# A change to a kernel

A Trainium2 kernel in Tile for eight cores. Each change is traced through the code before it is run; then its result is given, and at the end why.

## The inputs

From the reference program:

~~~python
D_MODEL = 2048
BATCH = 1
SEQ = 512
DEPTH = 1
MIX_WIDTH = D_MODEL
HG_DK = 128
HG_DV = 128
HG_HEADS = (MIX_WIDTH // 2) // HG_DV
HG_K = HG_HEADS * HG_DK
HG_V = HG_HEADS * HG_DV
GDN_DK = 128
GDN_DV = 128
GDN_HEADS = (MIX_WIDTH - HG_V) // GDN_DV
GDN_K = GDN_HEADS * GDN_DK
GDN_V = GDN_HEADS * GDN_DV
CONV_W = 4
CHUNK = 64
D_FF = 4 * D_MODEL
N_DIR = 2
EPS = 1e-6
IN_SPLITS = (HG_K, HG_K, HG_K, HG_V, HG_V,
             GDN_K, GDN_K, GDN_V, GDN_V,
             N_DIR * GDN_HEADS, N_DIR * GDN_HEADS)
IN_COLS = sum(IN_SPLITS)
kernel_name = "hymba_style_hgrn2_gated_deltanet_encoder_layer"
_first_inputs = setup_float32
_narrow_inputs = setup_float32
~~~

The reference program's inputs, by name, type and shape, before any split over the cores:

~~~text
x: bfloat16 [1, 512, 2048]
norm1_w: bfloat16 [1, 2048]
w_in: bfloat16 [1, 2048, 9248]
hg_lb_logits_fwd: bfloat16 [2, 1024]
hg_lb_logits_bwd: bfloat16 [2, 1024]
hg_norm_w: bfloat16 [1, 128]
gdn_conv_w: bfloat16 [1, 4, 3072]
gdn_a_log: bfloat16 [1, 2, 8]
gdn_dt_bias: bfloat16 [1, 2, 8]
gdn_norm_w: bfloat16 [1, 128]
w_out: bfloat16 [1, 2048, 2048]
norm2_w: bfloat16 [1, 2048]
w_mlp_in: bfloat16 [1, 2048, 8192]
w_mlp_out: bfloat16 [1, 8192, 2048]
final_norm_w: bfloat16 [2048]
~~~

## The kernel

This version passes the check below. Parts that the changes do not touch are left out, as marked.

~~~python
from contextlib import ExitStack
import numpy as np
import ml_dtypes
import concourse.bass as bass
import concourse.tile as tile
from concourse import mybir
ALL8 = ("core_a", "core_b", "hbm")
GROUPS = [list(range(8))]
BF = mybir.dt.bfloat16
F32 = mybir.dt.float32
U8 = mybir.dt.uint8
ACT = mybir.ActivationFunctionType
ALU = mybir.AluOpType
P, T, D, KT = 128, 512, 2048, 16
EPS = 1e-6
S_HQ, S_HFF, S_HFB, S_HI, S_HG, S_GQ, S_GK, S_GV, S_GZ = range(9)
def input_shard_spec():
    return {
        "hg_lb_logits_fwd": (None, ALL8),
        "hg_lb_logits_bwd": (None, ALL8),
        "gdn_a_log": (None, None, ALL8),
        "gdn_dt_bias": (None, None, ALL8),
        "x": (None, ("core_a", "core_b"), None),
        "norm1_w": (None, "hbm"),
        "norm2_w": (None, ALL8),
        "w_out": (None, None, ALL8),
        "w_mlp_in": (None, None, ALL8),
        "w_mlp_out": (None, None, ALL8),
        "final_norm_w": (ALL8,),
    }
def _const_bf():
    return np.eye(P).astype(ml_dtypes.bfloat16)
def _const_u8():
    r = np.arange(P)
    parts = []
    for l in range(7):
        sz = 1 << l
        cols = np.arange(P).reshape(-1, 2, sz)
        for kind in range(2):
            c = cols[:, 0 if kind == 0 else 1, :].reshape(-1)
            want = 1 if kind == 0 else 0
            m = ((r[:, None] // (2 * sz)) == (c[None, :] // (2 * sz))) & (((r[:, None] // sz) % 2) == want)
            parts.append(m)
    s, t = r[:, None], r[None, :]
    parts.append(s <= t)
    parts.append(s >= t)
    return np.concatenate(parts, 1).astype(np.uint8)
def kernel(tc, ins, outs):
    nc = tc.nc
    out = outs[0]
    V, S, G, PE = nc.vector, nc.scalar, nc.gpsimd, nc.tensor
    cbf_np, cu_np = _const_bf(), _const_u8()
    cbf_d = nc.inline_tensor(cbf_np, name="cbf_tab")
    cu_d = nc.inline_tensor(cu_np, name="cu_tab")
    pid_v = nc.vector.partition_id()
    with ExitStack() as top:
        wp = top.enter_context(tc.sbuf_pool(name="wp", bufs=1))
        cp = top.enter_context(tc.sbuf_pool(name="cp", bufs=1))
        pp = top.enter_context(tc.psum_pool(name="pp", bufs=1))
        ph1 = ExitStack()
        winp = top.enter_context(tc.sbuf_pool(name="winp", bufs=1))
        cq = ph1.enter_context(tc.sbuf_pool(name="cq", bufs=1))
        xst = ExitStack()
        xp = xst.enter_context(tc.sbuf_pool(name="xp", bufs=1))
        NB = {"s": 3, "h": 2, "a": 1}
        def psg(name, shape=(P, 512), dt=F32, tag="s"):
            return pp.tile(list(shape), dt, name=name, tag=tag, bufs=NB[tag])
        def psm(name, shape=(P, 512), dt=F32):
            return pp.tile(list(shape), dt, name=name, tag="mm", bufs=2)
        x = ins["x"]
        rows = cq.tile([64, P], BF, name="rows")
        cbf = cp.tile([P, cbf_np.shape[1]], BF, name="cbf")
        G.dma_start(out=cbf[:], in_=cbf_d[:, :])
        S.dma_start(out=rows[0:8, :], in_=ins["norm1_w"][0, :].rearrange("(a b) -> a b", b=P))
        S.preload_act_table_set("natural_log_exp_and_others")
        xq = winp.tile([P, 2, 1024], BF, name="xq", tag="whg")
        for f in range(2):
            nc.sync.dma_start(out=xq[:, f, :], in_=x[0, :, f * 1024:f * 1024 + 1024])
        pid = nc.sync.partition_id()
        ident = cbf[:, 0:128]
        w_in = ins["w_in"]
        wst = {}
        EV = KT * 256 + 32
        pair = {}
        def load_into(t_, si):
            wst[si] = t_
            nc.sync.dma_start(out=t_, in_=w_in[0, :, bass.ds(pid * P + si * 1024, P)].rearrange("(k p) c -> p k c", p=P))
        def load_stream(si):
            n_ = len(wst)
            if n_ % 2 == 0:
                pair[0] = winp.tile([P, EV], BF, name=f"wpair{n_ // 2}", tag=f"pair{n_ // 2}")
            load_into(pair[0][:, (n_ % 2) * 2048:(n_ % 2) * 2048 + 2048].rearrange("p (k c) -> p k c", c=P), si)
        load_stream(S_GK)
        wba = winp.tile([P, KT, 32], BF, name="wba", tag="wba")
        scal = cq.tile([P, 4], BF, name="scal")
        rows2 = cq.tile([32, P], BF, name="rows2")
        for s_ in (1, 0, 2):
            nc.sync.dma_start(out=rows2[4 * s_:4 + 4 * s_, :], in_=ins["gdn_conv_w"][0, :, bass.ds(pid * P + s_ * 1024, P)])
        nc.sync.dma_start(out=wba[:], in_=w_in[0, :, 9216:9248].rearrange("(k p) c -> p k c", p=P))
        nc.sync.dma_start(out=scal[:, 0:2], in_=ins["gdn_a_log"][0].rearrange("d h -> h d").partition_broadcast(P))
        nc.sync.dma_start(out=scal[:, 2:4], in_=ins["gdn_dt_bias"][0].rearrange("d h -> h d").partition_broadcast(P))
        cu = cq.tile([P, cu_np.shape[1]], U8, name="cu")
        nc.sync.dma_start(out=cu[:], in_=cu_d[:, :])
        G.dma_start(out=rows2[12:14, :], in_=ins["norm2_w"][0, :].rearrange("(a b) -> a b", b=P))
        G.dma_start(out=rows2[14:15, :], in_=ins["hg_norm_w"][:, :])
        G.dma_start(out=rows2[15:16, :], in_=ins["gdn_norm_w"][:, :])
        G.dma_start(out=rows2[16:18, :], in_=ins["hg_lb_logits_fwd"][:, :])
        G.dma_start(out=rows2[18:20, :], in_=ins["hg_lb_logits_bwd"][:, :])
        mk = cq.tile([P, 3, 2, P], BF, name="mk")
        tri, ntri, neg = [[mk[:, a, d, :] for d in range(2)] for a in range(3)]
        epsc = cp.tile([P, 2], F32, name="epsc")
        V.memset(epsc[:, 0:1], EPS)
        V.memset(epsc[:, 1:2], 128 * EPS)
        ones1 = cq.tile([P, P], BF, name="ones1")
        V.memset(ones1[:], 1.0)
        ones128 = cq.tile([P, P], BF, name="ones128")
        V.memset(ones128[:], 128.0)
        onesm = cp.tile([P, P], BF, name="onesm")
        V.memset(onesm[:], 1.0 / 128)
        zer = cq.tile([P, P], BF, name="zer")
        V.memset(zer[:], 0.0)
        rsF = cq.tile([P, T], BF, name="rsF")
        V.memset(rsF[:], 1.0)
        V.memset(rsF[:].rearrange("p (n c) -> p n c", c=128)[:, :, 0:1], 0.0)
        rsB = cq.tile([P, T], BF, name="rsB")
        V.memset(rsB[:], 1.0)
        V.memset(rsB[:].rearrange("p (n c) -> p n c", c=128)[:, :, 127:128], 0.0)
        def zero_bank(ap_):
            PE.matmul(ap_, zer[:], zer[:].unsqueeze(1).broadcast_to([P, 4, P]), start=True, stop=False, skip_group_check=True)
        hts = [winp.tile([P, 4, 2, 4, P], BF, name=f"ht{a}", tag=f"ht{a}") for a in range(2)]
        KA = [f * 8 + 2 * b + j for b in range(4) for j in range(2) for f in range(2)]
        KO = KA[::-1]
        def hk(kt):
            return hts[(kt % 8) // 4][:, :, kt // 8, kt % 4, :]
        xown8 = cp.tile([P, 8, 256], BF, name="xown8")
        cum = cq.tile([P, 14, 4, 64], U8, name="cum")
        ss1 = cp.tile([P, 4], F32, name="ss1")
        rstd1 = cp.tile([P, 1], F32, name="rstd1")
        junk = xp.tile([P, 1024], BF, name="junk")
        junk2 = xp.tile([P, 1024], BF, name="junk2")
        xs = xp.tile([P, 1024], BF, name="xs")
        vhg = winp.tile([P, 4, P], BF, name="vhg")
        bg = winp.tile([P, 4, 4], F32, name="bg")
        hs = [xp.tile([P, 2, P], BF, name=f"hs{b}") for b in range(4)]
        bgp = psg("bgp", (P, 4, 32), tag="h")
        def bg_mm(a):
            for tt in range(4):
                for kt in KA[4 * a:4 * a + 4]:
                    PE.matmul(bgp[:, tt, :], hk(kt)[:, tt, :], wba[:, kt, :], start=a + tt == 0 and kt == KA[0], stop=kt == KA[-1], skip_group_check=True)
        ET_ = mybir.EngineType
        with tc.collective(replica_groups=GROUPS, shared_outs=[hts[0][:], hts[1][:], xown8[:]], sems=5) as cc, \
                tc.manual_schedule(engines={ET_.PE, ET_.DVE, ET_.Activation, ET_.SP}):
            for q_ in range(2):
                sl = slice(q_ * 512, q_ * 512 + 512)
                S.activation(junk[:, sl], xq[:, q_, 0:512], ACT.Square, accum_out=ss1[:, q_:q_ + 1])
                V.scalar_tensor_tensor(out=junk2[:, sl], in0=xq[:, q_, 512:1024], scalar=1.0, in1=xq[:, q_, 512:1024],
                                       op0=ALU.mult, op1=ALU.mult, accum_out=ss1[:, 2 + q_:3 + q_])
            V.tensor_tensor(out=ss1[:, 0:1], in0=ss1[:, 0:1], in1=ss1[:, 2:3], op=ALU.add)
            V.scalar_tensor_tensor(out=ss1[:, 0:1], in0=ss1[:, 1:2], scalar=ss1[:, 0:1], in1=ss1[:, 3:4], op0=ALU.add, op1=ALU.add)
            rps = psg("rps", (P, 64), BF, "a")
            PE.transpose(rps[:, 0:8], rows[0:8, :], ident[0:8, 0:8])
            n1T = cq.tile([P, 8], F32, name="n1T")
            V.tensor_copy(n1T[:], rps[:, 0:8])
            S.activation(rstd1[:], ss1[:, 0:1], ACT.Ln, scale=1.0 / D, bias=epsc[:, 0:1])
            S.activation(rstd1[:], rstd1[:], ACT.Exp, scale=-0.5)
            for a in range(2):
                V.tensor_scalar(xs[:, 512 * a:512 * a + 512], xq[:].rearrange("p f c -> p (f c)")[:, bass.ds((pid_v % 2) * 1024 + 512 * a, 512)], rstd1[:, 0:1], None, op0=ALU.mult)
            for a in range(2):
                pst = psg(f"xT{a}", (P, 4, P), BF, "s")
                for j in range(4):
                    PE.transpose(pst[:, j], xs[:, (a * 4 + j) * P:(a * 4 + j + 1) * P], ident)
                for b in (2 * a, 2 * a + 1):
                    V.tensor_tensor(out=hs[b][:], in0=pst[:, 2 * b - 4 * a:2 * b - 4 * a + 2], in1=n1T[:, 2 * b:2 * b + 2].unsqueeze(2).broadcast_to([P, 2, P]), op=ALU.mult)
                    dst = hts[a][:, :, :, 2 * b - 4 * a:2 * b - 4 * a + 2, :].rearrange("p t f j c -> p (t f) j c")
                    inc = cc.remote_dma_broadcast_einops(dst, hs[b][:], remote_sem=cc.sems[b], repeat="R p j c -> S p R j c")
                    cc.wait_inc(cc.sems[b], inc, acquire=[dst])
            V.memset(pair[0][:, 2048:2049], 0.0)
            wps = psg("warm", tag="h")
            for i in range(5):
                PE.matmul(wps[:], ident, rsF[:], start=True, stop=True)
            x_sent = cc.last_trigger.ins
            with tc.issue_after(x_sent):
                cum_i = G.tensor_copy(cum[:], cu[:, 0:896].rearrange("p (a b) -> p a b", b=64).unsqueeze(2).broadcast_to([P, 14, 4, 64]))
            with tc.issue_after(cum_i.ins):
                inc = cc.remote_dma_broadcast_einops(xown8[:], xq[:].rearrange("p f c -> p (f c)"), remote_sem=cc.sems[4], rearrange="R p (S c) -> S p R c")
                cc.wait_inc(cc.sems[4], inc, acquire=[xown8[:]])
            xown = xown8[:, 0::2, :]
            if True:
                load_stream(S_HFF)
                load_stream(S_GQ)
                load_stream(S_GV)
                load_stream(S_HFB)
                load_stream(S_HI)
                load_stream(S_HQ)
                load_stream(S_GZ)
                load_into(winp.tile([P, KT, P], BF, name="whg", tag="whg")[:], S_HG)
                wo = wp.tile([P, KT, 256], BF, name="wo")
                nc.sync.dma_start(out=wo[:], in_=ins["w_out"][0].rearrange("(k p) c -> p k c", p=P))
                w1 = wp.tile([P, KT, 1024], BF, name="w1", tag="w1")
                for h in range(4):
                    nc.sync.dma_start(out=w1[:, 4 * h:4 * h + 4, :], in_=ins["w_mlp_in"][0, 512 * h:512 * h + 512, :].rearrange("(k p) c -> p k c", p=P))
                fnw = cp.tile([P, 256], BF, name="fnw")
                nc.sync.dma_start(out=fnw[:], in_=ins["final_norm_w"][0:256].partition_broadcast(P))
        xst.close()
        sp = ph1.enter_context(tc.sbuf_pool(name="sp", bufs=1, reuse_waits="tile"))
        rp2 = psg("rp2", (P, 64), BF, "a")
        PE.transpose(rp2[:, 0:20], rows2[0:20, :], ident[0:20, 0:20])
        cols = cp.tile([P, 20], F32, name="cols")
        V.tensor_copy(cols[:], rp2[:, 0:20])
        n2T = cols[:, 12:14]
        hgn, gdnn = cols[:, 14:15], cols[:, 15:16]
        CL = -40.0
        def tmp(name, tag, bufs):
            return sp.tile([P, T], F32, name=name, tag=tag, bufs=bufs)
        def proj(si, name, tag, bufs):
            ps = psm(name)
            for kt in KO:
                PE.matmul(ps[:], wst[si][:, kt, :], hk(kt), start=kt == KO[0], stop=kt == KO[-1])
            u = tmp(name + "_u", tag, bufs)
            with tc.high_priority(2000):
                V.tensor_scalar(u[:], ps[:], CL, None, op0=ALU.max)
            return u
        dg = cq.tile([P, 12, P], BF, name="dg")
        for i in (4, 5, 6, 7, 0, 1, 2, 3, 8, 9, 10, 11):
            V.tensor_scalar(dg[:, i, :], ident, cols[:, i:i + 1], None, op0=ALU.mult)
        def stream(si, name):
            ps = psm(name)
            ko = KA if si == S_GK else KO
            for kt in ko:
                PE.matmul(ps[:], wst[si][:, kt, :], hk(kt), start=kt == ko[0], stop=kt == ko[-1])
            u = sp.tile([P, T + 3], BF, name=name + "_pad", tag="upad", bufs=2)
            G.memset(u[:, 0:2], 0.0)
            G.memset(u[:, T + 2:T + 3], 0.0)
            with tc.high_priority(2000):
                S.copy(u[:, 2:T + 2], ps[:])
            return u
        def conv(u, name, cidx):
            pc = psg(name + "_c", tag="h" if cidx == 0 else "a")
            for j in range(4):
                PE.matmul(pc[:], dg[:, cidx * 4 + j, :], u[:, j:j + T], start=j == 0, stop=j == 3)
            return pc
        def conv_stream(si, name, cidx, outdt, pc=None):
            if pc is None:
                pc = conv(stream(si, name), name, cidx)
            uc, e = (tcb[:, 2, :], tcb[:, 3, :]) if cidx == 0 else (tcb[:, 0, :], tcb[:, 1, :])
            o = uc if outdt == F32 else sp.tile([P, T], outdt, name=name + "_s")[:]
            with tc.high_priority(400):
                V.tensor_scalar(uc, pc[:], CL, None, op0=ALU.max)
                S.activation(e, uc, ACT.Exp, scale=-1.0)
                S.activation(e, e, ACT.Ln, bias=1.0)
                S.activation(e, e, ACT.Exp, scale=-1.0)
                V.tensor_tensor(out=o, in0=uc, in1=e, op=ALU.mult)
            return o, e
        def l2n(oe, name, ones, eps):
            o, rn = oe
            sq = sp.tile([P, T], BF, name=name + "_sq", tag="sq", bufs=2)
            S.activation(sq[:], o, ACT.Square)
            pn = psg(name + "_n", tag="h")
            PE.matmul(pn[:], ones[:], sq[:], start=True, stop=True)
            S.activation(rn, pn[:], ACT.Ln, bias=eps)
            S.activation(rn, rn, ACT.Exp, scale=-0.5)
            r = sp.tile([P, T], BF, name=name + "_nb")
            V.tensor_tensor(out=r[:], in0=o, in1=rn, op=ALU.mult)
            return r
        for d in range(2):
            V.tensor_copy(tri[d], cu[:, 896 + d * P:1024 + d * P])
            V.tensor_scalar(ntri[d], tri[d], -1.0, 1.0, op0=ALU.mult, op1=ALU.add)
            V.tensor_scalar(neg[d], ntri[d], -1e9, None, op0=ALU.mult)
        gk_u = sp.tile([P, T + 3], BF, name="gk_pad", tag="upad", bufs=2)
        G.memset(gk_u[:, 0:2], 0.0)
        G.memset(gk_u[:, T + 2:T + 3], 0.0)
        gkp = psm("gk")
        gk_c = psg("gk_c", tag="a")
        with tc.manual_schedule(engines={ET_.PE, ET_.Activation, ET_.DVE}):
            for a in range(4):
                for kt in KA[4 * a:4 * a + 4]:
                    PE.matmul(gkp[:], wst[S_GK][:, kt, :], hk(kt), start=kt == KA[0], stop=kt == KA[-1])
                if a == 3:
                    S.copy(gk_u[:, 2:260], gkp[:, 0:258])
                    V.tensor_copy(gk_u[:, 260:T + 2], gkp[:, 258:T])
                bg_mm(a)
            V.tensor_copy(bg[:].unsqueeze(3), bgp[:].rearrange("p t (a h) -> p t a h", h=8)[:, :, :, bass.ds(pid_v, 1)])
            for h in range(2):
                for j in range(4):
                    PE.matmul(gk_c[:, h * 256:h * 256 + 256], dg[:, 4 + j, :], gk_u[:, h * 256 + j:h * 256 + j + 256], start=j == 0, stop=j == 3)
        tcb = winp.tile([P, 4, T], F32, name="tcb", tag="tcb")
        gk_uc, gk_e = tcb[:, 0, :], tcb[:, 1, :]
        kn_sq = sp.tile([P, T], BF, name="kn_sq", tag="sq", bufs=2)
        kn = sp.tile([P, T], BF, name="kn_nb")
        kn_n = psg("kn_n", tag="a")
        for h in range(2):
            sl = slice(h * 256, h * 256 + 256)
            u_, e_ = gk_uc[:, sl], gk_e[:, sl]
            V.tensor_scalar(u_, gk_c[:, sl], CL, None, op0=ALU.max)
            S.activation(e_, u_, ACT.Exp, scale=-1.0)
            S.activation(e_, e_, ACT.Ln, bias=1.0)
            S.activation(e_, e_, ACT.Exp, scale=-1.0)
            V.tensor_tensor(out=u_, in0=u_, in1=e_, op=ALU.mult)
            S.activation(kn_sq[:, sl], u_, ACT.Square)
            PE.matmul(kn_n[:, sl], ones1[:], kn_sq[:, sl], start=True, stop=True)
            S.activation(e_, kn_n[:, sl], ACT.Ln, bias=epsc[:, 0:1])
            S.activation(e_, e_, ACT.Exp, scale=-0.5)
            V.tensor_tensor(out=kn[:, sl], in0=u_, in1=e_, op=ALU.mult)
        beta = sp.tile([P, 4, 2], F32, name="beta")
        V.tensor_scalar(beta[:], bg[:, :, 0:2], CL, None, op0=ALU.max)
        S.activation(beta[:], beta[:], ACT.Exp, scale=-1.0)
        S.activation(beta[:], beta[:], ACT.Ln, bias=1.0)
        S.activation(beta[:], beta[:], ACT.Exp, scale=-1.0)
        nbeta = sp.tile([P, 4, 2], F32, name="nbeta")
        V.tensor_scalar(nbeta[:], beta[:], -1.0, None, op0=ALU.mult)
        za = sp.tile([P, 4, 2], F32, name="za")
        V.tensor_tensor(out=za[:], in0=bg[:, :, 2:4], in1=scal[:, 2:4].unsqueeze(1).broadcast_to([P, 4, 2]), op=ALU.add)
        ab = sp.tile([P, 4, 2], F32, name="ab")
        V.scalar_tensor_tensor(out=ab[:], in0=za[:], scalar=-1.0, in1=za[:], op0=ALU.mult, op1=ALU.max)
        S.activation(ab[:], ab[:], ACT.Exp, scale=-1.0)
        S.activation(ab[:], ab[:], ACT.Ln, bias=1.0)
        sfp = sp.tile([P, 4, 2], F32, name="sfp")
        V.scalar_tensor_tensor(out=sfp[:], in0=za[:], scalar=0.0, in1=ab[:], op0=ALU.max, op1=ALU.add)
        ea = sp.tile([P, 2], F32, name="ea")
        S.activation(ea[:], scal[:, 0:2], ACT.Exp)
        g = sp.tile([P, 2, 4], F32, name="g")
        V.scalar_tensor_tensor(out=g[:].rearrange("p d c -> p c d"), in0=sfp[:], scalar=-1.0,
                               in1=ea[:].unsqueeze(1).broadcast_to([P, 4, 2]), op0=ALU.mult, op1=ALU.mult)
        g3 = sp.tile([P, 2, 8], BF, name="g3")
        gr = sp.tile([P, 2, 8], F32, name="gr")
        gv = g[:].rearrange("p d c -> p (d c)")
        V.tensor_copy(g3[:, 0, :], gv)
        V.tensor_tensor(out=gr[:, 0, :], in0=gv, in1=g3[:, 0, :], op=ALU.subtract)
        V.tensor_copy(g3[:, 1, :], gr[:, 0, :])
        pcg = psg("pcg", (P, 2, 3, 4))
        for d in range(2):
            for i_, lh in enumerate((tri[d], ntri[d], ones1[:])):
                for k_ in range(2):
                    PE.matmul(pcg[:, d, i_, :], lh, g3[:, k_, d * 4:d * 4 + 4], start=k_ == 0, stop=k_ == 1)
        ngc = sp.tile([P, 2, 4], F32, name="ngc")
        V.tensor_scalar(ngc[:], pcg[:, :, 0, :], -1.0, None, op0=ALU.mult)
        ec = sp.tile([P, 2, 3, 4], F32, name="ec")
        S.activation(ec[:], pcg[:], ACT.Exp)
        egB, ET = [], []
        for d in range(2):
            pb = psg(f"gcB{d}", (P, 4, P))
            for c in range(4):
                for k_ in range(2):
                    PE.matmul(pb[:, c, :], g3[:, k_, d * 4 + c:d * 4 + c + 1].broadcast_to([P, P]), tri[d], start=c + k_ == 0, stop=False, skip_group_check=True)
            e_ = sp.tile([P, T], BF, name=f"egB{d}")
            S.activation(e_[:], pb[:].rearrange("p c t -> p (c t)"), ACT.Exp)
            egB.append(e_)
            for c in range(4):
                PE.matmul(pb[:, c, :], ident, neg[d], start=False, stop=True, skip_group_check=True)
            et = sp.tile([P, 4, P], BF, name=f"ET{d}")
            for c in range(4):
                S.activation(et[:, c, :], pb[:, c, :], ACT.Exp, bias=ngc[:, d, c:c + 1])
            ET.append(et)
        xn2T = cp.tile([P, 2, 4, P], BF, name="xn2T")
        idf2 = cp.tile([P, P], F32, name="idf2")
        G.tensor_copy(idf2[:], ident)
        pG = psg("pG", (P, 4, P))
        for c in range(4):
            PE.matmul(pG[:, c, :], kn[:, c * P:(c + 1) * P], kn[:, c * P:(c + 1) * P], start=True, stop=True)
        nat = []
        for d in range(2):
            n_ = sp.tile([P, 4, P], BF, name=f"nat{d}")
            for c in range(4):
                V.scalar_tensor_tensor(out=n_[:, c, :], in0=pG[:, c, :], scalar=nbeta[:, c, d:d + 1], in1=ET[d][:, c, :], op0=ALU.mult, op1=ALU.mult)
            nat.append(n_)
        pk = psg("pk", (P, 4, P), BF, "a")
        for c in range(4):
            PE.transpose(pk[:, c, :], kn[:, c * P:(c + 1) * P], ident)
        kT = sp.tile([P, 4, P], BF, name="kT")
        S.copy(kT[:], pk[:])
        kd, kst = [], []
        for d in range(2):
            a_ = sp.tile([P, 4, P], BF, name=f"kd{d}")
            G.tensor_tensor(out=a_[:], in0=kT[:], in1=ec[:, d, 0, :].unsqueeze(2).broadcast_to([P, 4, P]), op=ALU.mult)
            b_ = sp.tile([P, 4, P], BF, name=f"kst{d}")
            G.tensor_tensor(out=b_[:], in0=kT[:], in1=ec[:, d, 1, :].unsqueeze(2).broadcast_to([P, 4, P]), op=ALU.mult)
            kd.append(a_)
            kst.append(b_)
        X, Z, Y = [], [], []
        with tc.issue_after(x_sent):
            for d in range(2):
                x_ = sp.tile([P, 4, P], BF, name=f"X{d}")
                z_ = sp.tile([P, 4, P], BF, name=f"Z{d}")
                y_ = sp.tile([P, 4, P], BF, name=f"Y{d}")
                G.tensor_copy(x_[:], ident.unsqueeze(1).broadcast_to([P, 4, P]))
                G.tensor_copy(z_[:], ident.unsqueeze(1).broadcast_to([P, 4, P]))
                G.memset(y_[:], 0.0)
                X.append(x_)
                Z.append(z_)
                Y.append(y_)
        def colsel(t_, l, par):
            sz = 1 << l
            return t_[:].rearrange("p c (j b s) -> p (c j) b s", b=2, s=sz)[:, :, par, :]
        def lmask(l, kind):
            m = cu[:, (l * 2 + kind) * 64:(l * 2 + kind) * 64 + 64]
            return m
        def mview(ap_, l):
            return ap_.rearrange("p c (j s) -> p (c j) s", s=1 << l)
        def halfc(t_, l, par):
            return t_.rearrange("p (j b s) -> p j b s", b=2, s=1 << l)[:, :, par, :]
        for d in range(2):
            py = psg(f"py0{d}", (P, 4, P))
            for c in range(4):
                PE.matmul(py[:, c, :], nat[d][:, c, :], ident, start=True, stop=True)
            V.copy_predicated(colsel(X[d], 0, d), mview(cum[:, d], 0), colsel(py, 0, d))
            V.copy_predicated(colsel(Z[d], 0, 1 - d), mview(cum[:, 1 - d], 0), colsel(nat[d], 0, 1 - d))
        for l in range(1, 7):
            pys = []
            for d in range(2):
                py = psg(f"py{l}{d}", (P, 2, 4, 64))
                for c in range(4):
                    PE.matmul(py[:, 0, c, :], nat[d][:, c, :], halfc(X[d][:, c, :], l, d), start=True, stop=True)
                if l > 1:
                    for c in range(4):
                        PE.matmul(py[:, 1, c, :], X[d][:, c, :], halfc(ident, l - 1, 1 - d), start=True, stop=True)
                pys.append(py)
            for d in range(2):
                S.copy(colsel(Y[d], l, d), mview(pys[d][:, 0], l))
                if l > 1:
                    S.copy(colsel(Z[d], l - 1, 1 - d), mview(pys[d][:, 1], l - 1))
                pd = psg(f"pd{l}{d}", (P, 4, 64))
# ... lines 422 to 428 left out
                else:
                    V.copy_predicated(colsel(Z[d], l, 1 - d), mview(cum[:, l * 2 + 1 - d], l), mview(pd[:], l))
        uf = [proj(S_HFF, "hf0", "th", 5)]
        dl = sp.tile([P, 2], F32, name="dl")
        V.tensor_tensor(out=dl[:], in0=cols[:, 16:20:2], in1=cols[:, 17:20:2], op=ALU.subtract)
        V.tensor_scalar(dl[:], dl[:], CL, None, op0=ALU.max)
        lbt = sp.tile([P, 2], F32, name="lbt")
        S.activation(lbt[:], dl[:], ACT.Exp, scale=-1.0)
        S.activation(lbt[:], lbt[:], ACT.Ln, bias=1.0)
        nlk = sp.tile([P, 2], F32, name="nlk")
        V.scalar_tensor_tensor(out=nlk[:], in0=dl[:], scalar=-1.0, in1=lbt[:], op0=ALU.mult, op1=ALU.subtract)
# ... lines 440 to 467 left out
        for d in range(2):
            qk_ = sp.tile([P, 4, P], BF, name=f"qkT{d}")
            V.tensor_tensor(out=qk_[:], in0=pQ[:], in1=ET[d][:], op=ALU.mult)
            qkT.append(qk_)
            qe_ = sp.tile([P, T], BF, name=f"qe{d}")
# ... lines 473 to 478 left out
        vt = sp.tile([P, 4, P], BF, name="vt")
        S.copy(vt[:], pv[:])
        def x_own(h):
            pxo = psg(f"pxo{h}", (P, 2, 2, P), BF, "a")
            for j in range(2):
                for i_, tt in enumerate(HT[h]):
                    PE.transpose(pxo[:, j, i_, :], xown[:, tt, j * P:(j + 1) * P], ident)
            for j in range(2):
                S.activation(xn2T[:, j, HSEL[h], :], pxo[:, j], ACT.Copy, scale=n2T[:, j:j + 1])
        HSEL = [slice(1, 3), slice(0, 4, 3)]
        HT = [(1, 2), (0, 3)]
# ... lines 490 to 493 left out
        for d in range(2):
# ... lines 495 to 497 left out
            n_ = sp.tile([P, 4, P], BF, name=f"nw{d}")
            S.mul(n_[:], p_[:], -1.0)
            nw.append(n_)
        uw = []
        for d in range(2):
            p_ = psg(f"uw{d}", (P, 4, P))
            uw.append(p_)
        vn = [sp.tile([P, 4, P], BF, name=f"vn{d}") for d in range(2)]
# ... lines 506 to 513 left out
        for step in range(4):
            for d in range(2):
# ... lines 516 to 520 left out
                def omm(lh, rh):
                    cnt_o[c] += 1
                    PE.matmul(po[:, c, :], lh, rh, start=step + d == 0, stop=cnt_o[c] == (4 if c in (1, 2) else 3), skip_group_check=True)
                if step > 0:
                    omm(Sb[d][:], qe[d][:, c * P:(c + 1) * P])
                if step < 3:
                    pkv = psg(f"pkv{step}{d}", (P, P), tag="a")
                    PE.matmul(pkv[:], kst[d][:, c, :], vn[d][:, c, :], start=True, stop=True)
                    sb_ = sp.tile([P, P], BF, name=f"S{step}{d}", tag=f"S{d}", bufs=2)
# ... lines 530 to 536 left out
        for tt in range(4):
            for kt in KO:
                PE.matmul(hip[:, tt, :], hk(kt)[:, tt, :], wst[S_HI][:, kt, :], start=kt == KO[0], stop=kt == KO[-1])
        S.copy(vhg[:], hip[:])
        kxs, kos, fxs = [], [], []
        KB = [[(1, 0, 1), (2, 0, 2), (3, 0, 3)], [(2, 3, 4), (1, 2, 4), (0, 0, 4)]]
        for d in range(2):
# ... lines 544 to 553 left out
            fx = sp.tile([P, 68], F32, name=f"fx{d}")
# ... lines 555 to 564 left out
            k_ = sp.tile([P, T], BF, name=f"kx{d}")
            S.activation(k_[:], m_[:], ACT.Exp, scale=-1.0, bias=nlk[:, d:d + 1])
            k4 = k_[:].rearrange("p (n c) -> p n c", c=32)
            ks_ = sp.tile([P, T], BF, name=f"ksx{d}", tag="ksx", bufs=1)
            G.tensor_tensor(out=ks_[:].rearrange("p (n c) -> p n c", c=32), in0=k4, in1=fx[:, 16:32].unsqueeze(2).broadcast_to([P, 16, 32]), op=ALU.mult)
            ko = {}
            for i, j0, j1 in KB[d]:
                ko[i] = sp.tile([P, 4, (j1 - j0) * 32], BF, name=f"ko{d}{i}")
                G.tensor_tensor(out=ko[i][:].rearrange("p n (h c) -> p n h c", c=32), in0=k_[:].rearrange("p (n h c) -> p n h c", h=4, c=32)[:, :, j0:j1, :],
                                in1=offs[i].unsqueeze(3).broadcast_to([P, 4, j1 - j0, 32]), op=ALU.mult)
            S.activation(df[:], df[:], ACT.Exp)
            kxs.append(k_)
            kos.append(ko)
            fxs.append(fx)
            pt = psg(f"pt{d}", (P, 4, P), BF, "h")
            for p4 in range(4):
                PE.transpose(pt[:, p4, :], ks_[:, p4 * P:(p4 + 1) * P], ident)
            kt_ = sp.tile([P, 4, P], BF, name=f"kxT{d}")
# ... lines 583 to 587 left out
            sr = sp.tile([P, 4, P], BF, name=f"Sref{d}")
# ... lines 589 to 592 left out
            u_ = sp.tile([P, P], F32, name=f"U{d}")
# ... lines 594 to 597 left out
            Sref.append(sr)
        def c4(t_):
            return t_.rearrange("p (c t) -> p c t", c=4)
        qst = {}
        def hg_q(h):
            ps = psm(f"hq{h}", (P, 2, P))
            for kt in KO:
                PE.matmul(ps[:], wst[S_HQ][:, kt, :], hk(kt)[:, HSEL[h]], start=kt == KO[0], stop=kt == KO[-1])
            u = sp.tile([P, 2, P], F32, name=f"hq_u{h}", tag="tg", bufs=4)
            e = sp.tile([P, 2, P], F32, name=f"hq_e{h}", tag="tL", bufs=4)
            with tc.high_priority(400):
                V.tensor_scalar(u[:], ps[:], CL, None, op0=ALU.max)
                S.activation(e[:], u[:], ACT.Exp, scale=-1.0)
                S.activation(e[:], e[:], ACT.Ln, bias=1.0)
# ... lines 612 to 614 left out
            for d in range(2):
                fx = fxs[d]
                q_ = sp.tile([P, 2, P], BF, name=f"qx{h}{d}")
                V.tensor_tensor(out=q_[:], in0=u[:], in1=c4(hd_[d][:])[:, HSEL[h], :], op=ALU.mult)
                qi = sp.tile([P, 2, P], BF, name=f"qi{h}{d}")
# ... lines 620 to 624 left out
        def hg_attn(h):
            pa = psg(f"pa{h}", (P, 2, 2, P), tag="h")
            zero_bank(pa[:].rearrange("p d c t -> p (d c) t"))
            for d in range(2):
                k_, ko, q_ = kxs[d], kos[d], qst[h][0][d]
                for c_, c in enumerate(HT[h]):
                    for i in range(4):
# ... lines 632 to 636 left out
                    for i, j0, j1 in KB[d]:
                        PE.matmul(pa[j0 * 32:j1 * 32, d, c_, i * 32:i * 32 + 32], ko[i][:, c, :], q_[:, c_, i * 32:i * 32 + 32], start=False, stop=True,
                                  skip_group_check=True, tile_position=(0, j0 * 32))
            a_ = sp.tile([P, 2, 2, P], BF, name=f"aT{h}")
            with tc.issue_after(x_sent):
                G.memset(a_[:], 0.0)
            V.copy_predicated(a_[:], cu[:, 896:1152].rearrange("p (d t) -> p d t", d=2).unsqueeze(2).broadcast_to([P, 2, 2, P]), pa[:])
            qst[h] += (a_,)
        def hg_out(h):
            _, qis, a_ = qst[h]
            poh = psg(f"po_hg{h}", (P, 2, P), tag="h")
            for c_, n in enumerate(HT[h]):
                PE.matmul(poh[:, c_, :], vhg[:, n, :], a_[:, 0, c_, :], start=c_ == 0, stop=False, skip_group_check=True)
                PE.matmul(poh[:, c_, :], vhg[:, n, :], a_[:, 1, c_, :], start=False, stop=False, skip_group_check=True)
                if n > 0:
                    PE.matmul(poh[:, c_, :], Sref[0][:, n, :], qis[0][:, c_, :], start=False, stop=n == 3, skip_group_check=True)
                if n < 3:
                    PE.matmul(poh[:, c_, :], Sref[1][:, n, :], qis[1][:, c_, :], start=False, stop=True, skip_group_check=True)
            return poh
        mixh = [cp.tile([P, 2, P], BF, name=f"mixh{h}") for h in range(2)]
        mixg = [cp.tile([P, 2, P], BF, name=f"mixg{h}") for h in range(2)]
        def gate_stream(si, name, nw_, h):
            ps = psm(f"{name}{h}", (P, 2, P))
            for kt in KO:
                PE.matmul(ps[:], wst[si][:, kt, :], hk(kt)[:, HSEL[h]], start=kt == KO[0], stop=kt == KO[-1])
            u = sp.tile([P, 2, P], F32, name=f"{name}_u{h}", tag="tg", bufs=4)
            L = sp.tile([P, 2, P], F32, name=f"{name}_L{h}", tag="tL", bufs=4)
            with tc.high_priority(1000):
                V.tensor_scalar(u[:], ps[:], CL, None, op0=ALU.max)
                S.activation(L[:], u[:], ACT.Exp, scale=-1.0)
                S.activation(L[:], L[:], ACT.Ln, bias=1.0)
                V.tensor_scalar(u[:], u[:], nw_, None, op0=ALU.mult)
            return u, L
        def norm(po_ap, name, ptag, uL, dst, h, mid=None):
            w, L = uL
            sq = sp.tile([P, 2, P], BF, name=f"{name}_osq{h}", tag="sq2", bufs=2)
# ... lines 673 to 678 left out
            rn = sp.tile([P, 2, P], F32, name=f"{name}_orn{h}", tag="tn", bufs=2)
# ... lines 680 to 683 left out
        ex = [winp.tile([P, EV], BF, name=f"ex1_{j}", tag=f"pair{j}") for j in range(2)]
        evg, evh = [[ex[j][:, h * 2048:(h + 1) * 2048].rearrange("p (r c t) -> p r c t", r=8, c=2) for h in range(2)] for j in range(2)]
        ox = [cp.tile([P, 2, 2, P], F32, name=f"ox{h}") for h in range(2)]
        x2s = [cp.tile([P, 2, 2, P], BF, name=f"x2s{h}") for h in range(2)]
        ev2 = [winp.tile([P, EV], BF, name="ev2_0", tag="pair2")[:, 0:4096], winp.tile([P, 4096], BF, name="ev2_1", tag="tcb")[:]]
# ... lines 689 to 697 left out
        def mlp_in(h, f):
            ps = psm(f"mi{h}{f}", (P, 2, P))
            for kt in range(KT):
                PE.matmul(ps[:], w1[:, kt, f * P:(f + 1) * P], ev2[h][:, kt // 2, kt % 2], start=kt == 0, stop=kt == KT - 1)
            mi[h, f] = ps
        hid = winp.tile([P, EV], BF, name="hid", tag="pair3")[:, 0:4096].rearrange("p (a b c) -> p a b c", a=2, b=8)
        def mlp_act(h, f):
            ps = mi[h, f]
            rl = cp.tile([P, 256], F32, name=f"rl{h}{f}", tag="rl", bufs=2)
            S.activation(rl[:], ps[:].rearrange("p c t -> p (c t)"), ACT.Relu)
            V.tensor_tensor(out=hid[:, h, f, :], in0=rl[:], in1=rl[:], op=ALU.mult)
        ACT_PE_DVE = {ET_.PE, ET_.DVE, ET_.Activation}
# ... lines 710 to 712 left out
            def send(sem, dst, src, pat):
                inc = cc.remote_dma_broadcast_einops(dst, src, remote_sem=cc.sems[sem], repeat=pat)
                cc.wait_inc(cc.sems[sem], inc, acquire=[dst])
            def send_mix(h):
                send(3 * h, evg[h], mixg[h][:], "R p c t -> S p R c t")
                send(3 * h + 1, evh[h], mixh[h][:], "R p c t -> S p R c t")
            def out_proj(h):
                op = psg(f"op{h}", (P, 2, 2, P))
                for part, src in enumerate((evg[h], evh[h])):
                    for j in range(2):
                        for r in range(8):
                            PE.matmul(op[:, j], wo[:, 8 * (1 - part) + r, j * P:(j + 1) * P], src[:, r, :, :],
                                      start=part + j + r == 0, stop=part == 1 and r == 7, skip_group_check=True)
                for j in range(2):
                    V.scalar_tensor_tensor(out=x2s[h][:, j, :, :], in0=op[:, j], scalar=n2T[:, j:j + 1], in1=xn2T[:, j, HSEL[h], :], op0=ALU.mult, op1=ALU.add)
                send(3 * h + 2, ev2[h], x2s[h][:], "R p j c t -> S p R j c t")
                S.copy(ox[h][:], op[:])
# ... lines 730 to 750 left out
        w2 = [winp.tile([P, 16, 256], BF, name=f"w2_{h}", tag=f"ht{h}")[:] for h in range(2)] + [sp.tile([P, 16, 256], BF, name="w2_2")[:], winp.tile([P, EV], BF, name="w2_3", tag="pair0")[:, 0:4096].rearrange("p (a b) -> p a b", b=256)]
        def load_w2(h, eng):
            w2v = ins["w_mlp_out"][0].rearrange("(r f p) c -> p f r c", r=8, p=P)
            return [eng.dma_start(out=w2[h][:, 8 * j:8 * j + 8, :], in_=w2v[:, 2 * h + j, :, :]) for j in range(2)]
        x2 = sp.tile([P, 4, 256], F32, name="x2")
        ss2 = sp.tile([P, 4], F32, name="ss2")
        ssg = cp.tile([P, 8, 8], BF, name="ssg")
# ... lines 758 to 760 left out
        sst = sp.tile([P, 4], F32, name="sst")
        r2 = sp.tile([P, 4], F32, name="r2")
        hidg = [sp.tile([P, 8, 2, 256], BF, name=f"hidg{q_}")[:] for q_ in range(7)]
        hidg.append(winp.tile([P, EV], BF, name="hidg7", tag="pair1")[:, 0:4096].rearrange("p (a b c) -> p a b c", a=8, b=2))
        with tc.collective(replica_groups=GROUPS, shared_outs=hidg, sems=8) as cc:
            def residual(h):
                for i_, tt in enumerate(HT[h]):
                    px = psg(f"x2T{tt}", (P, 2, P), tag="h")
                    for j in range(2):
                        PE.transpose(px[:, j, :], ox[h][:, j, i_, :], idf2[:])
                    V.tensor_tensor(out=x2[:, tt, :], in0=px[:].rearrange("p j c -> p (j c)"), in1=xown[:, tt, :], op=ALU.add)
                    jk2 = sp.tile([P, 256], F32, name=f"jk2{tt}", tag="jk2", bufs=2)
                    S.activation(jk2[:], x2[:, tt, :], ACT.Square, accum_out=ss2[:, tt:tt + 1])
# ... lines 774 to 784 left out
        fint_ = wp.tile([P, KT * 1024], BF, name="fint", tag="w1")
        fint = fint_[:, 0:3 * 8 * 258].rearrange("p (n r c) -> p n r c", n=3, r=8)
        fin3 = [fint_[:, 8192 + 1040 * g_:8192 + 1040 * g_ + 1040].rearrange("p (r c) -> p r c", r=8) for g_ in range(2)]
        with tc.collective(replica_groups=GROUPS, shared_outs=[fint, *fin3, ssg[:]], sems=6) as cc, \
                tc.manual_schedule(engines={ET_.PE, ET_.DVE, ET_.Activation}):
            sss = cp.tile([P, 8], BF, name="sss")
# ... lines 791 to 797 left out
            def mlp_out(n_, tt):
                h, i_ = n_ // 2, n_ % 2
                nh = 2 if n_ == 3 else 1
                w_ = 256 // nh
                fs = sp.tile([P, 2, 130], BF, name=f"fs{tt}", tag="fs", bufs=4) if nh == 2 else sp.tile([P, 258], BF, name=f"fs{tt}", tag="fs", bufs=4)
                for g_ in range(nh):
                    c0 = g_ * w_
                    ps = psg(f"mo{tt}{g_}", (P, w_))
                    for q_ in range(4):
                        for fj in range(2):
                            for r in range(8):
                                PE.matmul(ps[:], hidg[h * 4 + q_][:, r, fj, i_ * P:(i_ + 1) * P], w2[q_][:, fj * 8 + r, c0:c0 + w_],
                                          start=q_ + fj + r == 0, stop=q_ == 3 and fj == 1 and r == 7)
                    y = sp.tile([P, w_], F32, name=f"y{tt}{g_}", tag="y", bufs=2)
                    V.scalar_tensor_tensor(out=y[:], in0=ps[:], scalar=r2[:, tt:tt + 1], in1=x2[:, tt, c0:c0 + w_], op0=ALU.mult, op1=ALU.add)
                    f_ = fs[:, g_, :] if nh == 2 else fs[:]
                    jk = sp.tile([P, 256], F32, name=f"jk{tt}{g_}", tag="jk2", bufs=2)
                    sf = sp.tile([P, 2], F32, name=f"sf{tt}{g_}", tag="sf", bufs=2)
# ... lines 816 to 818 left out
                    V.tensor_tensor(out=f_[:, w_ + 1:w_ + 2], in0=sf[:, 0:1], in1=f_[:, w_:w_ + 1], op=ALU.subtract)
                    k_ = n_ if nh == 1 else (3, 5)[g_]
                    dst = fint[:, n_] if nh == 1 else fin3[g_]
                    inc = cc.remote_dma_broadcast_einops(dst, f_, remote_sem=cc.sems[k_], repeat="R p c -> S p R c")
                    cc.wait_inc(cc.sems[k_], inc, acquire=[dst])
                    if n_ == 3 and g_ == 0:
                        final(2, order[2])
            def final3(tt):
                rf2 = sp.tile([P, 3], F32, name="rf3")
# ... lines 828 to 833 left out
                o_ = sp.tile([P, 8, 2, P], BF, name=f"o{tt}", tag="o", bufs=2)
                def cols_of(r0, r1):
                    return [(o_[:, r0:r1, g_, :], fin3[g_][:, r0:r1, 0:128]) for g_ in range(2)]
                def store(r0, r1):
                    nc.sync.dma_start(out=out[0, tt * P:(tt + 1) * P, 256 * r0:256 * r1], in_=o_[:, r0:r1].rearrange("p r g c -> p (r g c)"))
                for o__, f__ in cols_of(0, 4):
                    V.tensor_scalar(o__, f__, rf, None, op0=ALU.mult)
# ... lines 841 to 846 left out
            def final(n_, tt):
                rf = sp.tile([P, 1], F32, name=f"rf{tt}", tag="rf", bufs=2)
                V.reduce_sum(rf[:], fint[:, n_, :, 256:258], axis=mybir.AxisListType.XY)
                S.activation(rf[:], rf[:], ACT.Ln, scale=1.0 / D, bias=epsc[:, 0:1])
                S.activation(rf[:], rf[:], ACT.Exp, scale=-0.5)
                o_ = sp.tile([P, 8, 256], BF, name=f"o{tt}", tag="o", bufs=2)
                V.tensor_scalar(o_[:, 0:4, :], fint[:, n_, 0:4, 0:256], rf[:, 0:1], None, op0=ALU.mult)
                S.activation(o_[:, 4:8, :], fint[:, n_, 4:8, 0:256], ACT.Copy, scale=rf[:, 0:1])
                nc.sync.dma_start(out=out[0, tt * P:(tt + 1) * P, 0:1024], in_=o_[:, 0:4, :].rearrange("p r c -> p (r c)"))
                nc.sync.dma_start(out=out[0, tt * P:(tt + 1) * P, 1024:2048], in_=o_[:, 4:8, :].rearrange("p r c -> p (r c)"))
            order = (1, 2, 0, 3)
            for n_ in range(4):
                mlp_out(n_, order[n_])
                if 0 < n_ < 3:
                    final(n_ - 1, order[n_ - 1])
            final3(order[3])
~~~

## The check

Each version is built for the chip and then run in the instruction-level simulator with its race detector on. The run must end, and the outputs must be finite and agree with the reference within bounds. A version can fail by a data race, a semaphore race, a deadlock, NaN or inf, wrong values, a read of memory that it has not written, or a refusal by the build. The simulator fills memory that was never written with NaN and refuses most reads of bytes that still belong to an earlier tile. Tile gives a tile its slot at its first write; tiles of one tag take their slots in the order in which the code first writes them, while other ready work may be reordered; a deadlock over slots is found when the kernel is built.

## Change 1, to the kernel above

~~~diff
--- before.py
+++ after.py
@@ -82,14 +82,15 @@
         wst = {}
         EV = KT * 256 + 32
         pair = {}
-        def load_into(t_, si):
+        def load_into(t_, si, cuts=(0, KT)):
             wst[si] = t_
-            nc.sync.dma_start(out=t_, in_=w_in[0, :, bass.ds(pid * P + si * 1024, P)].rearrange("(k p) c -> p k c", p=P))
-        def load_stream(si):
+            for k0, k1 in zip(cuts[-2::-1], cuts[:0:-1]):
+                nc.sync.dma_start(out=t_[:, k0:k1, :], in_=w_in[0, k0 * P:k1 * P, bass.ds(pid * P + si * 1024, P)].rearrange("(k p) c -> p k c", p=P))
+        def load_stream(si, cuts=(0, KT)):
             n_ = len(wst)
             if n_ % 2 == 0:
                 pair[0] = winp.tile([P, EV], BF, name=f"wpair{n_ // 2}", tag=f"pair{n_ // 2}")
-            load_into(pair[0][:, (n_ % 2) * 2048:(n_ % 2) * 2048 + 2048].rearrange("p (k c) -> p k c", c=P), si)
+            load_into(pair[0][:, (n_ % 2) * 2048:(n_ % 2) * 2048 + 2048].rearrange("p (k c) -> p k c", c=P), si, cuts)
         load_stream(S_GK)
         wba = winp.tile([P, KT, 32], BF, name="wba", tag="wba")
         scal = cq.tile([P, 4], BF, name="scal")
@@ -100,7 +101,6 @@
         nc.sync.dma_start(out=scal[:, 0:2], in_=ins["gdn_a_log"][0].rearrange("d h -> h d").partition_broadcast(P))
         nc.sync.dma_start(out=scal[:, 2:4], in_=ins["gdn_dt_bias"][0].rearrange("d h -> h d").partition_broadcast(P))
         cu = cq.tile([P, cu_np.shape[1]], U8, name="cu")
-        nc.sync.dma_start(out=cu[:], in_=cu_d[:, :])
         G.dma_start(out=rows2[12:14, :], in_=ins["norm2_w"][0, :].rearrange("(a b) -> a b", b=P))
         G.dma_start(out=rows2[14:15, :], in_=ins["hg_norm_w"][:, :])
         G.dma_start(out=rows2[15:16, :], in_=ins["gdn_norm_w"][:, :])
@@ -174,7 +174,7 @@
                     dst = hts[a][:, :, :, 2 * b - 4 * a:2 * b - 4 * a + 2, :].rearrange("p t f j c -> p (t f) j c")
                     inc = cc.remote_dma_broadcast_einops(dst, hs[b][:], remote_sem=cc.sems[b], repeat="R p j c -> S p R j c")
                     cc.wait_inc(cc.sems[b], inc, acquire=[dst])
-            V.memset(pair[0][:, 2048:2049], 0.0)
+            V.memset(pair[0][:, 2048:2048 + 3 * 640].rearrange("p (a b) -> p a b", b=640)[:, :, 0:1], 0.0)
             wps = psg("warm", tag="h")
             for i in range(5):
                 PE.matmul(wps[:], ident, rsF[:], start=True, stop=True)
@@ -186,7 +186,8 @@
                 cc.wait_inc(cc.sems[4], inc, acquire=[xown8[:]])
             xown = xown8[:, 0::2, :]
             if True:
-                load_stream(S_HFF)
+                load_stream(S_HFF, (0, 5, 10, KT))
+                nc.sync.dma_start(out=cu[:], in_=cu_d[:, :])
                 load_stream(S_GQ)
                 load_stream(S_GV)
                 load_stream(S_HFB)
@@ -214,8 +215,9 @@
             return sp.tile([P, T], F32, name=name, tag=tag, bufs=bufs)
         def proj(si, name, tag, bufs):
             ps = psm(name)
-            for kt in KO:
-                PE.matmul(ps[:], wst[si][:, kt, :], hk(kt), start=kt == KO[0], stop=kt == KO[-1])
+            ko = range(KT - 1, -1, -1)
+            for kt in ko:
+                PE.matmul(ps[:], wst[si][:, kt, :], hk(kt), start=kt == ko[0], stop=kt == ko[-1])
             u = tmp(name + "_u", tag, bufs)
             with tc.high_priority(2000):
                 V.tensor_scalar(u[:], ps[:], CL, None, op0=ALU.max)
~~~

### Trace

1. The diff in order.
- `load_into` gains `cuts` and issues one SP DMA per piece; it touches `wst[si]`, `w_in`, and a `[P, 16, P]` view.
- `load_stream` passes `cuts` on; tags `pair0` to `pair3` keep their names.
- The early `nc.sync.dma_start(out=cu[:], in_=cu_d[:, :])` is removed; `cu = cq.tile(...)` stays.
- The DVE memset of one column of `pair[0]` becomes three columns, 640 apart.
- `load_stream(S_HFF, (0, 5, 10, KT))` cuts one load into three, and the `cu` DMA reappears directly after it.
- `proj` runs its 16 matmuls in the order 15 down to 0 in place of `KO`.

2. Does the slicing in `load_into` cover every row once? For the default `cuts=(0, 16)`, `cuts[-2::-1]` is `(0,)` and `cuts[:0:-1]` is `(16,)`, so one DMA with `k0, k1 = 0, 16`, rows 0 to 2048. For `(0, 5, 10, 16)` the first is `(10, 5, 0)` and the second `(16, 10, 5)`, giving 10–16, 5–10 and 0–5. Source rows are 1280–2048, 640–1280 and 0–640. The rearranged shapes are `[128, 6, 128]`, `[128, 5, 128]` and `[128, 5, 128]`, equal to `t_[:, k0:k1, :]`. The three pieces are disjoint and total 16 k-tiles, so coverage is exact. The partition dimension of 128 leads each side, and SP DMA of bf16 to bf16 needs no cast.

3. Where does the memset land? At that point `pair[0]` is `wpair0`, of `EV = 16*256+32 = 4128` columns. The slice `2048:2048+1920` ends at 3968, inside the tile. With `b=640`, the view is `[P, 3, 640]` and the first element of each group lies at 2048, 2688 and 3328. `S_HFF` is loaded when `len(wst)` is 1, so it takes columns 2048–4096 of the same tile. Piece 0–5 starts at 2048, piece 5–10 at 2048+5*128=2688, piece 10–16 at 2048+10*128=3328. Each piece therefore overlaps exactly one memset column, and each is traced later as a write after that write. Tile derives its semaphores from such overlaps, so every piece waits for the DVE memset and overwrites the zero. The `S_GK` half, 0–2048, is untouched. A VectorE memset with a strided bf16 SBUF output is legal.

4. Does splitting the load upset the rest of SP's queue? SP is under `manual_schedule`, so the three pieces, then `cu`, then `S_GQ` and the others go out in code order. The pieces wait for a DVE memset that depends on nothing later than SP. The sends of `hs` and `xq` do not need `S_HFF`. No cycle appears here.

5. Does `proj` still accumulate correctly? `ko = range(15, -1, -1)`: `ko[0]` is 15, `ko[-1]` is 0. The first matmul, kt=15, has `start=True`; kt=7 has neither; kt=0 has `stop=True`. The output is one whole `[128, 512]` fp32 bank of tag `mm`, and every kt from 15 to 0 appears once. The order also matches the load order of the pieces, 10–16 first. `hk(kt)` picks `hts[(kt % 8) // 4]`, defined for all 16. Only fp32 rounding order changes. The accumulation is sound.

6. Who writes `cu`, and before which reads? The tile is declared where it was, but its only printed write is now
`nc.sync.dma_start(out=cu[:], in_=cu_d[:, :])` after `load_stream(S_HFF, (0, 5, 10, KT))`. The readers in code order are:
- `cum_i = G.tensor_copy(cum[:], cu[:, 0:896]...)`, under `with tc.issue_after(x_sent)`;
- `V.tensor_copy(tri[d], cu[:, 896 + d * P:1024 + d * P])`, after the collective;
- `V.copy_predicated(a_[:], cu[:, 896:1152]...)` in `hg_attn`.
The last two follow the new DMA in the code and get a read-after-write dependency. The first is different: the block that holds `cum_i` stands between the `wps` warm-up matmuls and the second broadcast, and `load_stream(S_HFF, ...)` comes only after that broadcast, below `xown = xown8[:, 0::2, :]`. The hunk shows this too: `cc.wait_inc(cc.sems[4], ...)`, which follows `cum_i`, is context above the new DMA.

7. Could something still order the DMA ahead of `cum_i`? Tile tracks dependencies from the access history as instructions are traced. When `cum_i` is traced, `cu` has no write in its history, so no read-after-write edge can arise. When the DMA is traced later, the edge it gains is write-after-read: the DMA must follow `cum_i`. `tc.issue_after(x_sent)` orders `cum_i` behind the earlier trigger on its own engine and says nothing about SP. The manual schedule also covers SP but not GpSimd, and would only keep SP's own order. So the dependence is inverted, and `cum_i` reads 896 bytes per partition that nobody has written under that name. Before the change the DMA was traced well ahead of `cum_i`, and the read was covered.

8. Does any other write fill those bytes? `cu` is a tile of `cq` with its own name as tag and one slot. No memset touches it. A tile's slot comes at its first write, and here the first access is a read, so either the read has no slot behind it or it meets bytes never written. If it did run, the mask `cum` would hold fill bytes, and `copy_predicated` would use it as predicate for `X` and `Z`.

9. Remaining points. The extra SP DMAs add no SBUF. The `cuts` argument leaves `load_into(..., S_HG)` at its default. The new `proj` order touches `S_HFF` and the other callers of `proj` alike, and all 16 tiles are present in `wst`.

10. Weighing. Slices, gating columns and accumulation all close. One fault stands, certain on every schedule: `cum_i` reads `cu` ahead of its only write in code order, and the tracked dependence holds the write behind the read. Wrong predicates downstream would come after the read itself has been refused. A refusal at build for a tile read with no slot is a less likely face of the same fault. The forecast is that the check stops at a read of never-written memory, on the GpSimd copy into `cum`.

Verdict before the run: it reads memory that it has not written, or goes out of bounds (chance of passing: 3 in 100).

### Result

The version read memory that it had not written, or went out of bounds.

~~~text
concourse.bass_interp.WorkerFailure: Worker process crashed during simulation: 1 (exit code 1), 2 (exit code 1), 3 (exit code 1), 4 (exit code 1), 5 (exit code 1), 6 (exit code 1), 7 (exit code 1), 8 (exit code 1)
Worker 1 raised RuntimeError: Attempt to read data for sbuf tensor cu_135 (id: 13) accessed memory that's uninitialized
(The other workers' errors are in this exception's `raised`, and on stderr.)
~~~

## Why change 1 failed

Another version passed the same check. Against the failing version:

~~~diff
--- before.py
+++ after.py
@@ -175,6 +175,8 @@
                     inc = cc.remote_dma_broadcast_einops(dst, hs[b][:], remote_sem=cc.sems[b], repeat="R p j c -> S p R j c")
                     cc.wait_inc(cc.sems[b], inc, acquire=[dst])
             V.memset(pair[0][:, 2048:2048 + 3 * 640].rearrange("p (a b) -> p a b", b=640)[:, :, 0:1], 0.0)
+            load_stream(S_HFF, (0, 5, 10, KT))
+            nc.sync.dma_start(out=cu[:], in_=cu_d[:, :])
             wps = psg("warm", tag="h")
             for i in range(5):
                 PE.matmul(wps[:], ident, rsF[:], start=True, stop=True)
@@ -186,8 +188,6 @@
                 cc.wait_inc(cc.sems[4], inc, acquire=[xown8[:]])
             xown = xown8[:, 0::2, :]
             if True:
-                load_stream(S_HFF, (0, 5, 10, KT))
-                nc.sync.dma_start(out=cu[:], in_=cu_d[:, :])
                 load_stream(S_GQ)
                 load_stream(S_GV)
                 load_stream(S_HFB)
~~~

The message names `cu_135` as read while uninitialized. In the failing version the only printed write of `cu` is `nc.sync.dma_start(out=cu[:], in_=cu_d[:, :])` after `load_stream(S_HFF, (0, 5, 10, KT))`. Above it in code order stands `cum_i = G.tensor_copy(cum[:], cu[:, 0:896]...)`. Tile derives dependencies from the access history as instructions are traced, so the read finds no earlier write and gains no read-after-write wait; the later DMA gains a write-after-read edge and is held behind the read. `tc.issue_after(x_sent)` only orders the copy on its own engine. The message names the tensor but not the reader; it is `cum_i`, since no line is left out up to the DMA, `cum_i` is the only read traced before it, and every later read waits for the DMA. In the kernel before the change the DMA was traced soon after `cu = cq.tile(...)`, which protected this same read.

The repair adds the `S_HFF` load and the `cu` DMA directly after the `V.memset(...)` line, before `cum_i`, and removes the later copies. That cures the fault: the copy now waits for real data.

A chip would be harmed: by the code, `cum` would take whatever bytes the memory held, and `copy_predicated` uses `cum` as its predicate for `X` and `Z`. The deciding rule, program-order dependency tracking, comes from Tile's description together with the code; the message confirms the read.

The trace in hindsight. The forecast was right. Steps 6 and 7 decided it: the read of `cu` is traced before its only write, and the edge left holds the DMA behind the read. The recount agrees: memset columns 2048, 2688 and 3328 are the starts of pieces 0–5, 5–10 and 10–16, and 6+5+5 gives 16 k-tiles. Step 10 left open whether a read with no slot would be refused at build; the result settles that the build passed and the simulator stopped at the read. The passing version keeps the cuts, the three-column memset and the reversed `proj` order, so their closings in steps 2, 3 and 5 hold in the simulator. No step's verdict rested on left-out lines.

To carry over. When a load is moved down in Tile code, list every read of its tile and check that the write still stands above the first one in code order, including reads on another engine placed early with `tc.issue_after`.
